# A change to a kernel

A Trainium2 kernel in Tile. Each change is traced through the code before it is run; then its result is given, and at the end why.

## The inputs

From the reference program:

~~~python
D_MODEL = 1024
BATCH = 1
SEQ = 512
DEPTH = 1
CHUNK = 64
D_MIX = D_MODEL
D_RNN = D_MIX // 2
RNN_BLOCKS = 8
RNN_BLOCK = D_RNN // RNN_BLOCKS
CONV_WIDTH = 4
RG_C = 8.0
N_HEADS = 8
HEAD_DIM = 64
D_ATTN = N_HEADS * HEAD_DIM
IDX_HEADS = 8
IDX_DIM = 64
TOPK_KEYS_MAX = 256
Q_BLOCK = 128
N_EXPERTS = 32
TOPK_EXPERTS = 4
D_FF = D_MODEL
SWIGLU_ALPHA = 1.702
SWIGLU_LIMIT = 7.0
MOE_BLOCK = 256
EPS = 1e-6
IN_SPLITS = [D_RNN, D_RNN, D_ATTN, D_ATTN, D_ATTN, IDX_HEADS * IDX_DIM, IDX_DIM, IDX_HEADS]
D_IN = sum(IN_SPLITS)
kernel_name = "hybrid_rglru_dsa_moe_adaln"
_drawn_inputs = setup_inputs
def setup_inputs(seed: int = 0) -> dict:
    key = jax.random.key(seed)
    ks = jax.random.split(key, 26)
    f32 = jnp.float32
    L = DEPTH
    def nrm(k, shape, scale):
        return jax.random.normal(k, shape, f32) * scale
    a_c = jax.random.uniform(ks[12], (L, D_RNN), f32, 0.81, 0.998)
    sig = a_c ** (1.0 / RG_C)
    return {
        "x": nrm(ks[0], (BATCH, SEQ, D_MODEL), 1.0),
        "c": nrm(ks[1], (BATCH, D_MODEL), 1.0),
        "w_ada": nrm(ks[2], (L, D_MODEL, 6 * D_MODEL), 0.5 * D_MODEL ** -0.5),
        "b_ada": nrm(ks[3], (L, 6 * D_MODEL), 0.02),
        "norm1_g": 1.0 + nrm(ks[4], (L, D_MODEL), 0.02),
        "w_in": nrm(ks[5], (L, D_MODEL, D_IN), D_MODEL ** -0.5),
        "conv_w": nrm(ks[6], (L, CONV_WIDTH, D_RNN), CONV_WIDTH ** -0.5),
        "conv_b": nrm(ks[7], (L, D_RNN), 0.02),
        "w_rg_a": nrm(ks[8], (L, RNN_BLOCKS, RNN_BLOCK, RNN_BLOCK), RNN_BLOCK ** -0.5),
        "b_rg_a": nrm(ks[9], (L, D_RNN), 0.02),
        "w_rg_x": nrm(ks[10], (L, RNN_BLOCKS, RNN_BLOCK, RNN_BLOCK), RNN_BLOCK ** -0.5),
        "b_rg_x": nrm(ks[11], (L, D_RNN), 0.02),
        "lru_lambda": jnp.log(sig) - jnp.log1p(-sig),
        "q_norm_g": 1.0 + nrm(ks[13], (L, HEAD_DIM), 0.02),
        "k_norm_g": 1.0 + nrm(ks[14], (L, HEAD_DIM), 0.02),
        "kidx_norm_g": 1.0 + nrm(ks[15], (L, IDX_DIM), 0.02),
        "rg_out_g": 1.0 + nrm(ks[16], (L, D_RNN), 0.02),
        "attn_out_g": 1.0 + nrm(ks[17], (L, D_ATTN), 0.02),
        "w_out": nrm(ks[18], (L, D_MIX, D_MODEL), D_MIX ** -0.5),
        "norm2_g": 1.0 + nrm(ks[19], (L, D_MODEL), 0.02),
        "w_router": nrm(ks[20], (L, D_MODEL, N_EXPERTS), D_MODEL ** -0.5),
        "b_router": nrm(ks[21], (L, N_EXPERTS), 0.01),
        "w1": nrm(ks[22], (L, N_EXPERTS, D_MODEL, 2 * D_FF), D_MODEL ** -0.5),
        "b1": nrm(ks[23], (L, N_EXPERTS, 2 * D_FF), 0.02),
        "w2": nrm(ks[24], (L, N_EXPERTS, D_FF, D_MODEL), D_FF ** -0.5),
        "b2": nrm(ks[25], (L, N_EXPERTS, D_MODEL), 0.02),
    }
def setup_inputs(seed=0):
    import zlib
    import numpy as np
    out = dict(_drawn_inputs(seed))
    spreads = {}
    factors = {'norm1_g': 3.487,
     'conv_b': 3.69,
     'b_rg_a': 8.0,
     'b_rg_x': 8.0,
     'q_norm_g': 8.0,
     'k_norm_g': 8.0,
     'kidx_norm_g': 4.812,
     'rg_out_g': 8.0,
     'attn_out_g': 8.0,
     'norm2_g': 3.954,
     'b_router': 7.618,
     'b1': 8.0,
     'b2': 43.744}
    for name, (base, spread) in spreads.items():
        noise = np.random.default_rng([zlib.crc32(name.encode()), seed]).standard_normal(out[name].shape)
        drawn = base * np.exp(spread * noise) if base else spread * noise
        out[name] = __import__('jax').numpy.asarray(drawn.astype(out[name].dtype))
    for name, factor in factors.items():
        out[name] = (out[name] * factor).astype(out[name].dtype)
    return out
~~~

## The kernel

This version passes the check below. Parts that the changes do not touch are left out, as marked.

~~~python
from contextlib import ExitStack
from functools import partial
import concourse.bass as bass
import concourse.tile as tile
from concourse import mybir
from concourse._compat import with_exitstack
F32 = mybir.dt.float32
F32R = mybir.dt.float32r
BF = mybir.dt.bfloat16
I32 = mybir.dt.int32
AF = mybir.ActivationFunctionType
OP = mybir.AluOpType
AX = mybir.AxisListType
PSUM = bass.MemoryType.PSUM
DRAM = bass.MemoryType.DRAM
S, D, H, HD, E, FF = 512, 1024, 8, 64, 32, 1024
NT = S // 128
KD = D // 128
EPS = 1e-6
NEG = -1.0e30
GONE = -3.0e38
LIMIT = 7.0
GLU_MAX = 6.9999532
CAP = 128
ARENA = 191
SLOT = 16
MAGIC = float(0x5F1FFFF9)
def at(ap, off, dims):
    return bass.AP(tensor=ap.tensor, offset=ap.offset + off, ap=dims)
@with_exitstack
def layer(ctx, tc, x, c, w_ada, b_ada, norm1_g, w_in, conv_w, conv_b, w_rg_a, b_rg_a, w_rg_x, b_rg_x,
# ... lines 32 to 34 left out
    V, A, T, G = nc.vector, nc.scalar, nc.tensor, nc.gpsimd
    dbg = dbg or {}
    def dump(name, t):
        if name in dbg:
            nc.gpsimd.dma_start(dbg[name], t)
    const = ctx.enter_context(tc.tile_pool(name="const", bufs=1))
    dram = ctx.enter_context(tc.tile_pool(name="dram", bufs=1, space=DRAM))
    psp = ctx.enter_context(tc.tile_pool(name="psp", bufs=1, space=PSUM))
    base = (nc.sbuf_usable_end - ARENA * 1024) // 1024 * 1024
    views = {}
    h2_d = dram.tile([S, D], F32, name="h2_d")
    mod_d = dram.tile([4, D], F32, name="mod_d")
    out_rows = out[0]
    bk = [psp.tile([128, 512], F32, name=f"bank{i}") for i in range(8)]
    turn = {}
    def bank(*which):
        n = turn[which] = turn.get(which, -1) + 1
        return bk[which[n % len(which)]]
    def mem(kb, *shape, dt=F32):
        n = 1
        for d in shape:
            n *= d
        key = (kb, n, dt)
        if key not in views:
            assert kb * 1024 % 32 == 0 and kb * 1024 + n * (2 if dt == BF else 4) <= nc.sbuf_usable_end - base
            views[key] = nc.alloc_sbuf_tensor_at(f"mem{len(views)}", [128, n], dt, offset=base + int(kb * 1024)).ap()
        v = views[key]
        if len(shape) > 1:
            names = "abcd"[:len(shape)]
            v = v.rearrange(f"p ({' '.join(names)}) -> p {' '.join(names)}", **dict(zip(names, shape)))
        return v
    def pair(kb, blocks, n, per, src):
        step = per * n / 256
        raw = [mem(kb + step * j, per, n) for j in range(blocks // per)]
        for j, t in enumerate(raw):
            src(t, slice(j * per, j * per + per))
        return raw, [mem(kb + step * j, per, n, dt=F32R) for j in range(blocks // per)]
    R = [SLOT * i for i in range(7)]
    hh, hl = mem(R[5], KD, S, dt=F32R), mem(R[6], KD, S, dt=F32R)
    qiT = mem(R[3], H, S, dt=F32R)
    zq, zk = mem(R[3], NT, 512), mem(R[3] + 8, NT, 512)
    yR, yB = mem(R[4], 4, S), mem(R[4] + 8, NT, 512)
    zv = mem(112, NT, 512)
# ... lines 78 to 85 left out
    rls = [mem(165.75 + 2 * j, S) for j in range(2)]
# ... lines 87 to 94 left out
    g1r = mem(157.75, D)
# ... lines 96 to 98 left out
    G.iota(jp, pattern=[[1, 128]], base=0, channel_multiplier=-1)
    ident = const.tile([128, 128], F32)
    V.tensor_scalar(ident, jp, 0.0, None, op0=OP.is_equal)
    later = const.tile([128, 128], BF)
    V.tensor_scalar(later, jp, 0.0, None, op0=OP.is_gt)
    onesb = const.tile([128, 128], BF)
    V.memset(onesb, 1.0)
    ones = const.tile([128, 32], F32)
    V.memset(ones, 1.0)
    slots = const.tile([128, 128], BF)
    G.iota(slots, pattern=[[1, 128]], base=0, channel_multiplier=0, allow_small_or_imprecise_dtypes=True)
    tok = const.tile([128, NT], F32)
    G.iota(tok, pattern=[[128, NT]], base=0, channel_multiplier=1, allow_small_or_imprecise_dtypes=True)
    fold = const.tile([128, E], F32)
# ... lines 113 to 115 left out
    def rstd_of(ss, n, name, t=None):
        if t is None:
            t = const.tile([128, 3, ss.shape[-1]], F32, name=name, tag=name, bufs=2)
        v, y, q = t[:, 0], t[:, 1], t[:, 2]
        V.tensor_scalar(v, ss, 1.0 / n, EPS, op0=OP.mult, op1=OP.add)
        yi = y.bitcast(I32)
        V.tensor_scalar(yi, v.bitcast(I32), 1, None, op0=OP.logical_shift_right)
        V.tensor_scalar(yi, yi, -1.0, MAGIC, op0=OP.mult, op1=OP.add)
        for a, b in ((0.703952253, 0.703952253 * 2.38924456), (0.5, 1.5), (0.5, 1.5)):
            V.scalar_tensor_tensor(q, y, -a, v, op0=OP.mult, op1=OP.mult)
            V.tensor_mul(q, q, y)
            V.scalar_tensor_tensor(y, q, b, y, op0=OP.add, op1=OP.mult)
        return y
    def hilo(hi, lo, src, sub=None):
        A.copy(hi, src)
        (sub or V).tensor_sub(lo, src, hi)
    def mm3(p, ah, al, bh, bl, k, n):
        T.matmul(p, ah, bh, start=(k == 0), stop=False)
        T.matmul(p, al, bh, start=False, stop=False)
        T.matmul(p, ah, bl, start=False, stop=(k == n - 1))
    for i in range(NT):
        nc.sync.dma_start(xn[:, i], x[0, i * 128:(i + 1) * 128, :])
    cc = const.tile([128, KD], F32)
    nc.scalar.dma_start(cc, at(c, 0, [[KD, 128], [1, KD]]))
# ... lines 140 to 142 left out
    for k in range(KD):
        nc.sync.dma_start(ada[k], wa_v[:, k, 0:2 * D])
    sv = mem(188, 128)[0:67]
    r0 = 0
# ... lines 147 to 155 left out
    def load_vki(t, ks):
        nc.sync.dma_start(t[:, :, 0:256], wi_v[:, ks, 2304:2560])
        nc.sync.dma_start(t[:, :, 256:328], wi_v[:, ks, 3072:3144])
    def load_in(kb, c0, n=512):
        return pair(kb, KD, n, 2, lambda t, ks: nc.sync.dma_start(t, wi_v[:, ks, c0:c0 + n]))
    def part_of(t, a, b):
        return [v[:, :, a:b] for v in t[0]], [v[:, :, a:b] for v in t[1]]
    ss = const.tile([128, NT], F32)
    for i in range(NT):
        A.activation(mem(R[0] + 4 * i, D), xn[:, i, :], AF.Square, accum_out=ss[:, i:i + 1])
    w_vki = pair(R[2], KD, 328, 2, load_vki)
    w_qi = load_in(R[0], 2560)
    w_xr = load_in(R[1], 0)
    rs1 = rstd_of(ss, D, "rs1")
    for i in range(NT):
        V.tensor_scalar(xn[:, i, :], xn[:, i, :], rs1[:, i:i + 1], None, op0=OP.mult)
    svt = const.tile([128, 67], F32)
# ... lines 173 to 176 left out
    cs = const.tile([128, KD], F32)
    A.activation(cs, cc, AF.Tanh, scale=0.5)
    V.scalar_tensor_tensor(cs, cs, 1.0, cc, op0=OP.add, op1=OP.mult)
    V.tensor_scalar(cs32, cs[:, :, None].to_broadcast([128, KD, 32]), 0.5, None, op0=OP.mult)
    xT = [mem(112 + 2 * k, S) for k in range(4)] + [mem(131.375 + 2 * k, S) for k in range(4)]
    pa = bank(6)
    for k in range(KD):
# ... lines 184 to 187 left out
        for i in range(NT):
            T.transpose(p[:, i * 128:(i + 1) * 128], xn[:, i, k * 128:(k + 1) * 128], ident)
        (A.copy if k % 2 else V.tensor_copy)(xT[k], p)
    ada1 = mem(184.75, 512)
    V.tensor_copy(ada1, pa)
# ... lines 193 to 195 left out
    A1 = const.tile([128, KD], F32)
    B1 = const.tile([128, KD], F32)
    for o, b, m in ((A1, 0, 64), (B1, 1, 0)):
        V.tensor_add(o.rearrange("p (g j) -> p g j", g=2), pt[:, :, m:m + 64:32].rearrange("p j g -> p g j"),
                     bcols[:, b, :].rearrange("p (g j) -> p g j", g=2))
    V.scalar_tensor_tensor(A1, A1, 1.0, bcols[:, 2, :], op0=OP.add, op1=OP.mult)
    for k in range(KD):
        h = mem(176.75 + 2 * (k % 4), S)
        (G if k % 2 else V).tensor_scalar(h, xT[k], A1[:, k:k + 1], B1[:, k:k + 1], op0=OP.mult, op1=OP.add)
        A.activation(hh[:, k, :], xT[k], AF.Identity, scale=A1[:, k:k + 1], bias=B1[:, k:k + 1])
        V.tensor_sub(hl[:, k, :], h, hh[:, k, :])
    V.tensor_scalar(svt[:, 20:28], svt[:, 20:28], 0.5, None, op0=OP.mult)
    cw = lambda j, b: svt[:, j * 4 + b:j * 4 + b + 1]
    cb = lambda b: svt[:, 16 + b:17 + b]
    bra = lambda b: svt[:, 20 + b:21 + b]
    brx = lambda b: svt[:, 24 + b:25 + b]
    grg = lambda b: svt[:, 32 + b:33 + b]
    gat = lambda b: svt[:, 36 + b:37 + b]
    gq, gk, gki = svt[:, 40:41], svt[:, 41:42], svt[:, 42:43]
    coef = const.tile([128, 4], F32)
    A.activation(coef, svt[:, 28:32], AF.Exp, scale=-1.0)
    A.activation(coef, coef, AF.Ln, bias=1.0)
    V.tensor_scalar(coef, coef, -4.0, None, op0=OP.mult)
    npiece = [0]
    def split_in(raw, low, sub=None):
        npiece[0] += 1
        hi = mem(whi_at[(npiece[0] + 1) % 2], KD, raw[0].shape[2], dt=F32R)
        for q in range(4):
            hilo(hi[:, 2 * q:2 * q + 2], low[q], raw[q], sub)
        return hi, lambda k: low[k // 2][:, k % 2]
    def tok_piece(t, evac, sub=None):
        n = t[0][0].shape[2]
        hi, lo = split_in(*t, sub)
        for i in range(NT):
            p = bank(0, 1)
            sl = slice(i * 128, (i + 1) * 128)
            for k in range(KD):
                mm3(p[:, :n], hh[:, k, sl], hl[:, k, sl], hi[:, k, :], lo(k), k, KD)
            evac(i, p)
    def ch_piece(t, evac, b0, sub=None):
        hi, lo = split_in(*t, sub)
        for b in range(2):
            p = bank(0, 1)
            sl = slice(b * 128, (b + 1) * 128)
            for k in range(KD):
                mm3(p, hi[:, k, sl], lo(k)[:, sl], hh[:, k, :], hl[:, k, :], k, KD)
            evac(b0 + b, p)
    def halves(piece, t, evac, sub=None):
        for a in range(2):
            piece(part_of(t, 256 * a, 256 * a + 256), *evac(a), sub)
    def ev_vki(i, p):
        A.copy(zv[:, i, 256:512], p[:, 0:256])
        A.copy(kiwi[:, i, :], p[:, 256:328])
    def ev_tok(z, c0):
        return lambda i, p: A.copy(z[:, i, c0:c0 + 256], p[:, :256])
    def ev_qi(b, p):
        a, o = 2 * b, 2 * b + 1
        A.copy(qiT[0:64, a, :], p[0:64])
        V.tensor_sub(qiT[64:128, a, :], p[0:64], qiT[0:64, a, :])
        A.copy(qiT[64:128, o, :], p[64:128])
        V.tensor_sub(qiT[0:64, o, :], p[64:128], qiT[64:128, o, :])
    def ev_xr(b, p):
        A.copy(xrp[:, b, 3:], p)
    def ev_xg(b, p):
        A.copy(gx[:, b, :], p)
    hi, lo = split_in(*w_vki, G)
    ps = [bk[j] for j in (0, 1, 4, 5)]
    for third in range(2):
        for k in range(KD):
            for i in range(NT):
                sl = slice(i * 128, (i + 1) * 128)
                if third:
                    T.matmul(ps[i][:, :328], hh[:, k, sl], lo(k), start=False, stop=(k == KD - 1))
                else:
                    T.matmul(ps[i][:, :328], hh[:, k, sl], hi[:, k, :], start=(k == 0), stop=False)
                    T.matmul(ps[i][:, :328], hl[:, k, sl], hi[:, k, :], start=False, stop=False)
    for i in range(NT):
        ev_vki(i, ps[i])
    halves(ch_piece, w_qi, lambda a: (ev_qi, 2 * a))
    ssk = const.tile([128, NT], F32)
    for i in range(NT):
        A.activation(rls[0][:, 0:HD], kiwi[:, i, 0:HD], AF.Square, accum_out=ssk[:, i:i + 1])
    rki = rstd_of(ssk, HD, "rs1")
    p = bank(4, 5)
    for i in range(NT):
        kd = kds.rearrange("p (i a d) -> p i a d", i=NT, a=2)[:, i]
        V.tensor_scalar(kd, kiwi[:, i, None, 0:HD].to_broadcast([128, 2, HD]), rki[:, i:i + 1], None, op0=OP.mult)
        T.transpose(p[:, i * 128:(i + 1) * 128], kd.rearrange("p a b -> p (a b)"), ident)
    A.activation(kih, p, AF.Copy, scale=gki)
    V.scalar_tensor_tensor(kil, p, gki, kih, op0=OP.mult, op1=OP.subtract)
    wis = const.tile([128, NT, H], F32)
    V.tensor_scalar(wis, kiwi[:, :, HD:], float(8 ** -0.5), None, op0=OP.mult)
    rl_n = [0]
    def scores(i):
        n = 128 * (i + 1)
        sc = mask[i]
        for h in range(H):
# ... lines 293 to 296 left out
            rl_n[0] += 1
            rl = rls[rl_n[0] % 2]
            A.activation(rl[:, :n], p[:, :n], AF.Relu, scale=float(HD ** -0.5))
            if h == 0:
                V.tensor_scalar(sc[:, :n], rl[:, :n], wis[:, i, 0:1], None, op0=OP.mult)
            else:
                V.scalar_tensor_tensor(sc[:, :n], rl[:, :n], wis[:, i, h:h + 1], sc[:, :n], op0=OP.mult, op1=OP.add)
        V.memset(sc[0:64, n - 64:n], NEG)
    m8s = [[const.tile([128, 8], F32, name=f"m8{i}{j}") for j in range(2)] for i in range(1, NT)]
    def select(i, r):
        sc, m8 = mask[i], m8s[i - 1][r % 2]
        V.max(m8, sc)
        V.match_replace(sc, m8, sc, GONE)
        if r == 15:
            V.tensor_scalar(sc, sc, 0.5 * GONE, NEG, op0=OP.is_gt, op1=OP.mult)
# ... lines 312 to 314 left out
    def load_bd():
        G.memset(bd, 0.0)
        for g, w in enumerate((w_rg_a, w_rg_x)):
            for s in range(2):
                nc.sync.dma_start(bd[s * 64:(s + 1) * 64, g, :, s * 64:(s + 1) * 64],
                                    w[0, s::2].rearrange("b i j -> i b j"))
    rg_u, rg_m = mem(174.75, 4, S), mem(182.75, 4, S)
    def rg_in(b):
        u, m, a = rg_u[:, b], rg_m[:, b], xrp[:, b, 3:]
        A.activation(u, xrp[:, b, 0:S], AF.Identity, scale=cw(0, b), bias=cb(b))
        for j in range(1, 4):
            V.scalar_tensor_tensor(u, xrp[:, b, j:j + S], cw(j, b), u, op0=OP.mult, op1=OP.add)
        pr, pi = bank(4, 5), bank(4, 5)
        T.matmul(pr, bd[:, 0, b, :], u, start=True, stop=True)
        T.matmul(pi, bd[:, 1, b, :], u, start=True, stop=True)
        A.activation(m, pr, AF.Tanh, scale=0.5, bias=bra(b))
        A.activation(pi, pi, AF.Tanh, scale=0.5, bias=brx(b))
        V.scalar_tensor_tensor(u, pi, 1.0, u, op0=OP.add, op1=OP.mult)
        A.activation(a, m, AF.Exp, scale=coef[:, b:b + 1], bias=coef[:, b:b + 1])
        A.activation(m, m, AF.Tanh, scale=coef[:, b:b + 1], bias=coef[:, b:b + 1])
        A.activation(pr, a, AF.Square)
        V.scalar_tensor_tensor(m, pr, 1.0, m, op0=OP.add, op1=OP.mult)
    def rg_out():
        A.activation(rg_m, rg_m, AF.Sqrt, scale=-0.25)
        A.activation(gx, gx, AF.Gelu_apprx_tanh)
        for b in range(4):
            G.tensor_mul(rg_u[:, b], rg_u[:, b], rg_m[:, b])
            V.tensor_tensor_scan(yR[:, b], xrp[:, b, 3:], rg_u[:, b], 0.0, OP.mult, OP.add)
            G.tensor_mul(yR[:, b], gx[:, b], yR[:, b])
    nld = [0]
    ats = (174.75, 182.75), (R[3], R[3] + 8, 157.75)
    def modulate(st):
        va, vb = ((2, 4), (3, 5))[st]
        brow, rowf, n2row = [mem(R[4] + 2 * j, 512) for j in range(3)]
        for u, v in enumerate((va, vb)):
            nc.sync.dma_start(brow[64 * u:64 * u + 64, :], at(b_ada, v * D, [[512, 2], [0, 32], [1, 512]]))
        if st == 0:
            nc.sync.dma_start(n2row[64:128, :], at(norm2_g, 0, [[512, 2], [0, 32], [1, 512]]))
        p = bank(7)
        for k in range(KD):
            nld[0] += 1
            t = mem(ats[st][nld[0] % len(ats[st])], 2, D)
            nc.sync.dma_start(t, wa_v[:, k].rearrange("p (v n) -> p v n", v=6)[:, va:vb + 1:vb - va])
            for g in range(4):
                T.matmul(p[32 * g:32 * g + 32, :], cs32[:, k, :], t[:, g // 2, 512 * (g % 2):512 * (g % 2) + 512],
                         start=(k == 0), stop=(k == KD - 1))
        V.tensor_add(rowf, p, brow)
        if st == 0:
            V.scalar_tensor_tensor(rowf[64:128, :], rowf[64:128, :], 1.0, n2row[64:128, :], op0=OP.add, op1=OP.mult)
        nc.sync.dma_start(mod_d[2 * st:2 * st + 2, :].rearrange("v (h n) -> (v h) n", h=2), rowf[0:128:32, :])
    for i in range(1, NT):
        scores(i)
    modulate(0)
    for r in range(16):
        select(1, r)
    G.memset(xrp[:, :, 0:3], 0.0)
    load_bd()
    w_xg = load_in(R[2], 512)
    halves(ch_piece, w_xr, lambda a: (ev_xr, 2 * a), G)
    w_k = load_in(R[0], 1536)
    modulate(1)
    for b in range(4):
        rg_in(b)
    halves(ch_piece, w_xg, lambda a: (ev_xg, 2 * a), G)
    rg_out()
    w_v = load_in(R[1], 2048, 256)
    dump("gx", gx)
    dump("xr", xrp)
    dump("yR", yR)
    def norm_heads(z, name, kb, tmp):
        sa = const.tile([128, NT * H], F32, name="sa" + name)
        for i in range(NT):
            sq = tmp[i % 2].rearrange("p (h d) -> p h d", h=H)
            A.activation(sq, z[:, i].rearrange("p (h d) -> p h d", h=H), AF.Square)
            V.reduce_sum(sa[:, i * H:(i + 1) * H], sq, axis=AX.X)
        return rstd_of(sa, HD, name, mem(kb, 3, NT * H)).rearrange("p (i h) -> p i h", i=NT)
    def prep_k(pr, r):
        k2 = mem(R[4] + 8 + 4 * (pr % 2), NT, 2, 2, HD)
        for i in range(NT):
            z = zk[:, i, pr * 128:(pr + 1) * 128].rearrange("p (h d) -> p h d", h=2)
            V.tensor_mul(k2[:, i], z[:, :, None, :].to_broadcast([128, 2, 2, HD]),
                         r[:, i, 2 * pr:2 * pr + 2, None, None].to_broadcast([128, 2, 2, HD]))
        for s in range(2):
            a = slice(64 * s, 64 * s + 64)
            p = bank(4, 5)
            for i in range(NT):
                T.transpose(p[:, i * 128:(i + 1) * 128], k2[:, i, s].rearrange("p a d -> p (a d)"), ident)
            A.activation(kh[:, 2 * pr + s, :], p, AF.Copy, scale=gk)
            V.scalar_tensor_tensor(kl[a, pr, :], p[a], gk[a], kh[a, 2 * pr + s, :], op0=OP.mult, op1=OP.subtract)
    def prep_q(pr):
        p = bank(4, 5)
        for i in range(NT):
            T.transpose(p[:, i * 128:(i + 1) * 128], zq[:, i, pr * 128:(pr + 1) * 128], ident)
        for s in range(2):
            a, b = slice(64 * s, 64 * s + 64), slice(64 - 64 * s, 128 - 64 * s)
            h = 2 * pr + s
            A.activation(qT[a, h, :], p[a], AF.Copy, scale=gq[a])
            V.scalar_tensor_tensor(qT[b, h, :], p[a], gq[a], qT[a, h, :], op0=OP.mult, op1=OP.subtract)
    def rows_of(t, v):
        nc.sync.dma_start(t, at(mod_d, v * D, [[0, 128], [1, D]]))
    def split_out(a, kb, g):
        raw, low = wo[a]
        hi = mem(kb, 4, D, dt=F32R)
        for b in range(4):
            G.tensor_mul(raw[b][:, 0], raw[b][:, 0], g1r)
            A.activation(hi[:, b], raw[b][:, 0], AF.Copy, scale=g(b))
            V.scalar_tensor_tensor(low[b][:, 0], raw[b][:, 0], g(b), hi[:, b], op0=OP.mult, op1=OP.subtract)
        return hi, [v[:, 0] for v in low]
    ssA = const.tile([128, NT], F32)
    mh, ml = mem(R[3] + 8, 4, S, dt=F32R), mem(R[4], 4, S, dt=F32R)
    def rg_half():
        p = bank(7)
        sq = mem(R[4] + 8, 4, S)
        for b in range(4):
            A.activation(sq[:, b], yR[:, b], AF.Square)
            T.matmul(p[32 * b:32 * b + 32, :], ones, sq[:, b], start=True, stop=True)
        V.tensor_copy(sq[:, 0], p)
        p = bank(7)
        for i in range(NT):
            T.matmul(p[:, i:i + 1], sq[:, 0, i * 128:(i + 1) * 128], fold[:, 0:1], start=True, stop=True)
        V.tensor_copy(ssA, p[:, 0:NT])
        r = rstd_of(ssA, 512, "rs1")
        for b in range(4):
            hilo(mh[:, b], ml[:, b], yR[:, b])
        wh, wl = split_out(0, R[1], grg)
        return r, wh, wl
    def rg_out_half(i, n, r, wh, wl):
        p = bank(0, 1, 2, 3)
        ns = slice(n * 512, (n + 1) * 512)
        for b in range(4):
            sl = slice(i * 128, (i + 1) * 128)
            mm3(p, mh[:, b, sl], ml[:, b, sl], wh[:, b, ns], wl[b][:, ns], b, 4)
        V.scalar_tensor_tensor(part[:, i, ns], p, r[:, i:i + 1], part[:, i, ns], op0=OP.mult, op1=OP.add)
    halves(tok_piece, w_k, lambda a: (ev_tok(zk, 256 * a),), G)
    rk = norm_heads(zk, "k", 191, rls)
    tok_piece(w_v, ev_tok(zv, 0))
    for pr in range(4):
        prep_k(pr, rk)
    w_q = load_in(R[2], 1024)
    wo_v = w_out[0].rearrange("(b p) n -> p b n", p=128)
    wo = [None, None]
    def load_wo(a):
        wo[a] = pair(R[2 * a], 4, D, 1, lambda t, bs: nc.sync.dma_start(t, wo_v[:, 4 * a + bs.start:4 * a + bs.stop]))
    load_wo(0)
    rows_of(g1r, 0)
    brt = const.tile([128, E], F32)
    nc.sync.dma_start(brt, at(b_router, 0, [[0, 128], [1, E]]))
    nc.sync.dma_start(wrt, w_router[0].rearrange("(p k) e -> p k e", k=KD))
    half_a = rg_half()
    halves(tok_piece, w_q, lambda a: (ev_tok(zq, 256 * a),))
    for i in range(NT):
        nc.sync.dma_start(part[:, i], x[0, i * 128:(i + 1) * 128, :])
    load_wo(1)
    rg = [partial(rg_out_half, i, n, *half_a) for i in (3, 2, 1, 0) for n in range(2)]
    for f in rg[0:4]:
        f()
    rq = norm_heads(zq, "q", 191.5, [mem(174.75 + 2 * j, S) for j in range(2)])
    for i in range(NT):
        z = zq[:, i].rearrange("p (h d) -> p h d", h=H)
        (G if i % 2 else V).tensor_mul(z, z, rq[:, i, :, None].to_broadcast([128, H, HD]))
    for pr in range(4):
        prep_q(pr)
    natt = [0]
    def attend(i, between):
        n = 128 * (i + 1)
        ts = slice(i * 128, (i + 1) * 128)
        po = bank(6, 7)
        sums = const.tile([128, 2, H], F32, name="sums", tag="sums", bufs=2)
        def values(h, PT):
            for j in range(i + 1):
                T.matmul(po[:, h * HD:(h + 1) * HD], PT[:, j, :], zv[:, j, h * HD:(h + 1) * HD],
                         start=(j == 0), stop=(j == i))
        for h in range(H):
            pr, s = h // 2, h % 2
            a = slice(64 * s, 64 * s + 64)
            p = bank(0, 1, 2, 3)
            T.matmul(p[:, :n], qT[:, h, ts], kh[:, h, :n], start=True, stop=False)
            T.matmul(p[:, :n], qT[a, h, ts], kl[a, pr, :n], start=False, stop=True)
            natt[0] += 1
            P, PT = Ps[natt[0] % 4], PTs[natt[0] % 4]
            low = const.tile([128, 1], F32, name="low", tag="low", bufs=4)
            V.tensor_tensor_reduce(P[:, :n], p[:, :n], mask[i], -float(HD ** -0.5), 3.0e38, OP.add, OP.min, low)
            A.activation(P[:, :n], P[:, :n], AF.Exp, scale=-1.0, bias=low, accum_out=sums[:, 0, h:h + 1])
            if s and between:
                between.pop(0)()
            pp = bank(4, 5)
            for j in range(i + 1):
                T.transpose(pp[:, j * 128:(j + 1) * 128], P[:, j * 128:(j + 1) * 128], ident)
            (A.copy if h % 2 else V.tensor_copy)(PT[:, 0:i + 1, :], pp[:, :n].rearrange("p (j q) -> p j q", j=i + 1))
            values(h, PT)
        V.reciprocal(sums[:, 1], sums[:, 0])
        V.tensor_mul(yB[:, i].rearrange("p (h d) -> p h d", h=H), po.rearrange("p (h d) -> p h d", h=H),
                     sums[:, 1, :, None].to_broadcast([128, H, HD]))
    selb = const.tile([128, NT, E], BF)
    gts = const.tile([128, NT, E], F32)
    c0 = const.tile([128, E], F32)
    def router_weights():
        cols = const.tile([128, 2, KD], F32, name="cols2")
        for j in range(2):
            nc.sync.dma_start(cols[:, j, :], at(mod_d, (1 + j) * D, [[KD, 128], [1, KD]]))
        p = bank(0, 1, 2, 3)
        for k in range(KD):
            T.matmul(p[:, :E], cols[:, 1, k:k + 1].to_broadcast([128, 128]), wrt[:, k, :], start=(k == 0), stop=(k == KD - 1))
        V.tensor_add(c0, p[:, :E], brt)
        V.tensor_mul(wrt, wrt, cols[:, 0, :, None].to_broadcast([128, KD, E]))
    def mix_in(i):
        y = yB[:, i]
        ssB = const.tile([128, 1], F32, name="ssB", tag="ssB", bufs=2)
        A.activation(sqB, y, AF.Square, accum_out=ssB)
        r = rstd_of(ssB, 512, "rB")
        bh, bl = [mem(R[3] + 2 * j, 4, 128, dt=F32R) for j in range(2)]
        p = bank(4, 5).rearrange("p (b t) -> p b t", b=4)
        for b in range(4):
            T.transpose(p[:, b], y[:, b * 128:(b + 1) * 128], ident)
        hilo(bh, bl, p)
        return bh, bl, r
    def mix_half(i, n, bh, bl, r, wh, wl):
        p = bank(0, 1, 2, 3)
        ns = slice(n * 512, (n + 1) * 512)
        for b in range(4):
            mm3(p, bh[:, b], bl[:, b], wh[:, b, ns], wl[b][:, ns], b, 4)
        V.scalar_tensor_tensor(part[:, i, ns], p, r, part[:, i, ns], op0=OP.mult, op1=OP.add)
    def router_tile(i):
        o = part[:, i]
        x2T, h2 = mem((116, 112, R[0], R[0])[i], KD, 128), mem((128, 124, R[0] + 4, R[0] + 4)[i], D)
        for q in range(2):
            p = bank(4, 5)
            for k in range(4):
                T.transpose(p[:, k * 128:(k + 1) * 128], o[:, 4 * q + k::KD], ident)
            A.copy(x2T[:, 4 * q:4 * q + 4, :], p.rearrange("p (k t) -> p k t", k=4))
        ss2 = const.tile([128, 1], F32, name="ss2", tag="ss2", bufs=2)
        A.activation(h2, o, AF.Square, accum_out=ss2)
        p = bank(0, 1, 2, 3)
        for k in range(KD):
            T.matmul(p[:, :E], x2T[:, k, :], wrt[:, k, :], start=(k == 0), stop=(k == KD - 1))
        r = rstd_of(ss2, D, "r2")
        lg = const.tile([128, E], F32, name="lgr", tag="lgr", bufs=2)
        V.scalar_tensor_tensor(lg, p[:, :E], r, c0, op0=OP.mult, op1=OP.add)
        if "logits" in dbg:
            nc.gpsimd.dma_start(dbg["logits"][i * 128:(i + 1) * 128, :], lg)
        m8 = const.tile([128, 12], F32, name="m8r", tag="m8r", bufs=2)
        V.max(m8[:, 0:8], lg)
        V.tensor_scalar(m8[:, 8:12], m8[:, 0:4], -1.0, None, op0=OP.mult)
        V.memset(m8[:, 4:8], 3.0e38)
        mr = const.tile([128, E], F32, name="mr", tag="mr", bufs=2)
        V.match_replace(mr, m8[:, 0:8], lg, GONE)
        V.tensor_scalar(selb[:, i, :], mr, 0.5 * GONE, None, op0=OP.is_lt)
        st = const.tile([128, 6], F32, name="str", tag="str", bufs=2)
        A.activation(st[:, 2:6], m8[:, 0:4], AF.Exp, bias=m8[:, 8:9], accum_out=st[:, 0:1])
        A.activation(lg, lg, AF.Exp, bias=m8[:, 8:9])
        for q in range(2):
            ns = slice(q * 512, (q + 1) * 512)
            V.scalar_tensor_tensor(h2[:, ns], o[:, ns], r, A2r[:, ns], op0=OP.mult, op1=OP.mult)
            (V if q else G).tensor_add(h2[:, ns], h2[:, ns], sh2r[:, ns])
        nc.gpsimd.dma_start(h2_d[i * 128:(i + 1) * 128, :], h2)
        V.reciprocal(st[:, 1:2], st[:, 0:1])
        V.scalar_tensor_tensor(gts[:, i, :], lg, st[:, 1:2], selb[:, i, :], op0=OP.mult, op1=OP.mult)
    for r in range(16):
        for i in (2, 3):
            select(i, r)
    upto_me = mem(191.5, 128, dt=BF)
    V.tensor_sub(upto_me, onesb, later)
    attend(3, rg[4:6])
    half_b = split_out(1, R[5], gat)
    b1t = const.tile([96, 2 * FF], BF)
    for n in range(2):
        ns = slice(n * FF, (n + 1) * FF)
        b1f = mem(R[3] + 4, FF)
        for j in range(3):
            nc.sync.dma_start(b1f[32 * j:32 * j + 32], b1[0, :, ns])
        b1o = b1f[0:96].rearrange("p (f two) -> p f two", two=2)[:, :, 1]
        G.tensor_scalar(b1o, b1o, 1.0, None, op0=OP.add)
        G.tensor_copy(b1t[:, ns], b1f[0:96])
        for j in range(1, 3):
            for q in range(j, 3):
                c = slice(32 * q, 32 * q + 32)
                G.tensor_sub(b1f[c], b1f[c], b1t[c, ns])
                G.tensor_copy(b1t[c, ns], b1f[c])
    m3 = mix_in(3)
    attend(2, rg[6:7] + [partial(mix_half, 3, n, *m3, *half_b) for n in range(2)])
    m2 = mix_in(2)
    attend(1, rg[7:8] + [partial(mix_half, 2, n, *m2, *half_b) for n in range(2)])
    router_weights()
    for t, v in ((A2r, 1), (sh2r, 2)):
        rows_of(t, v)
    router_tile(3)
    m1 = mix_in(1)
    attend(0, [partial(mix_half, 1, n, *m1, *half_b) for n in range(2)])
    router_tile(2)
    m0 = mix_in(0)
    for n in range(2):
        mix_half(0, n, *m0, *half_b)
    router_tile(1)
    router_tile(0)
    BT = 32
    BLOCKS = [3, 3] + [4] * 6 + [3] * 10 + [2] * 12 + [1] * 2
    ranks = {n: [r for r in range(2, E) if BLOCKS[r] == n] for n in (1, 2, 3, 4)}
    ORDER = [0, 1] + [ranks[n].pop(0) for n in [4, 2, 3, 2, 3] * 5 + [4, 2, 1, 2, 1]]
    NBS = [BLOCKS[r] for r in ORDER]
    xgs = [mem(144, D), mem(112, D), mem(116, D)]
    xTs = [mem(124 + 4 * j, KD, CAP) for j in range(2)]
    aT = mem(132, 4, 2, 128)
    biasb = [mem(136 + 2 * j, 512) for j in range(2)]
    act = mem(140, 4, 256)
    ys = mem(120, D)
    g2h = mem(187, 512)
    b2f = mem(183, D)
    ysum = mem(189, 512)
# ... lines 623 to 625 left out
    idx_all = const.tile([128, E], I32)
    gate_h = const.tile([128, 2, E], F32)
    spread = mem(180, 256).rearrange("p (r m b t) -> p r m b t", r=2, m=2, b=2)
    foldb = const.tile([128, 2], BF)
    rpos = const.tile([128, E], F32)
    tgs = [const.tile([128, 2, 8], F32, name=f"rtg{j}") for j in range(2)]
    sels = const.tile([128, NT, E], BF)
    gtss = const.tile([128, NT, E], F32)
    perm = const.tile([128, E], F32)
    permb = const.tile([128, E], BF)
    ids = const.tile([128, E], I32)
    cnt = const.tile([128, E], F32)
    pos = const.tile([128, NT, E], F32)
    pay = const.tile([128, NT, E, 5], BF)
    gone = const.tile([128, E], F32)
# ... lines 641 to 645 left out
    for i in range(NT):
        G.memset(pay[:, i, :, 0], float(i))
        G.tensor_copy(pay[:, i, :, 1], tok[:, 0:1].to_broadcast([128, E]))
    for j in range(E):
        G.memset(rpos[:, j:j + 1], float(ORDER[j]))
        G.memset(gone[:, j:j + 1], float(BT * NBS[j]))
    for j in range(2):
        nc.sync.dma_start(g2h[64 * j:64 * j + 64, :], at(mod_d, 3 * D + 512 * j, [[0, 64], [1, 512]]))
    for i in range(NT):
        nc.sync.dma_start(b2f[32 * i:32 * i + 32], b2[0])
    def places(sel, gate, c0, c1):
        n = c1 - c0
        pp, pn = bank(2, 3), bank(2, 3)
        for i in range(NT):
            c = slice(i * E, i * E + n)
            for j in range(i):
                T.matmul(pp[:, c], onesb, sel[:, j, c0:c1], start=(j == 0), stop=False)
# ... lines 663 to 666 left out
        un, df, rem = [mem(132 + 0.5 * j, NT, E)[:, :, 0:n] for j in range(3)]
        V.tensor_add(un, pn[:, :NT * E].rearrange("p (i e) -> p i e", i=NT)[:, :, 0:n], tok[:, :, None].to_broadcast([128, NT, n]))
        V.tensor_sub(df, pp[:, :NT * E].rearrange("p (i e) -> p i e", i=NT)[:, :, 0:n], un)
        V.tensor_mul(df, df, sel[:, :, c0:c1])
# ... lines 671 to 677 left out
    def rank_experts():
        p = bank(2, 3)
        for i in range(NT):
            T.matmul(p[32 * i:32 * i + 32, 0:128], gts[:, i, :], ident, start=True, stop=True)
        A.copy(gT, p[:, 0:128])
        pc = bank(2, 3)
        for j in range(NT):
            T.matmul(pc[:, 0:E], onesb, selb[:, j, :], start=(j == 0), stop=(j == NT - 1))
        key = mem(133.5, 3, E)
        mine = mem(134, 8)
        V.tensor_scalar(key[:, 1], slots[:, 0:E], -1.0, float(E - 1), op0=OP.mult, op1=OP.add)
        V.tensor_scalar(key[:, 2, 0:2], key[:, 1, 0:2], float(E * 1024), None, op0=OP.mult)
        V.tensor_add(key[:, 1, 0:2], key[:, 1, 0:2], key[:, 2, 0:2])
        V.scalar_tensor_tensor(key[:, 0], pc[:, 0:E], float(E), key[:, 1], op0=OP.mult, op1=OP.add)
        V.tensor_mul(key[:, 2], key[:, 0], fold)
        V.reduce_sum(mine[:, 1:2], key[:, 2], axis=AX.X)
# ... lines 694 to 701 left out
        p = bank(2, 3)
        T.matmul(p[:, 0:E], tok[0:E, 0:1].to_broadcast([E, 128]), perm[0:E], start=True, stop=True)
        V.tensor_copy(ids, p[:, 0:E])
        V.tensor_scalar(sels, gtss, 0.0, None, op0=OP.is_gt)
# ... lines 706 to 709 left out
    def wslot(blocks, n, src):
        nslot[0] += 1
        kb = slots_at[(nslot[0] - 1) % len(slots_at)]
        t = [mem(kb + 8 * j, blocks, n) for j in range(2)]
        for j in range(2):
            nc.sync.dma_start(t[j], src(j))
        return t
    nroute = [0]
    def route(e0, n, place=None, load=None):
        place = place or (lambda i, e: pos[:, i, e:e + 1])
        load = load or (lambda i, e: pay[:, i, e, :])
        p = bank(4, 5)
        for e in range(e0, e0 + n):
            oh = mem(181 + e % 2, NT, CAP, dt=BF)
            for i in range(NT):
                V.tensor_scalar(oh[:, i, :], slots, place(i, e), None, op0=OP.is_equal)
# ... lines 726 to 728 left out
        v = const.tile([128, 8, 5], F32, name="rtv", tag="rtv", bufs=2)
        nroute[0] += 1
        tg = tgs[nroute[0] % 2]
        V.tensor_copy(v[:, :n], p[:, :8 * n].rearrange("p (n c) -> p n c", c=8)[:, :, 0:5])
        V.scalar_tensor_tensor(tg[:, 0, :n], v[:, :n, 0], 128.0, v[:, :n, 1], op0=OP.mult, op1=OP.add)
        V.tensor_copy(idx_all[:, e0:e0 + n], tg[:, 0, :n])
        V.tensor_add(v[:, :n, 2], v[:, :n, 2], v[:, :n, 3])
# ... lines 736 to 740 left out
    def gather(r, to, nb):
        a = slice(0, BT * nb)
        G.indirect_dma_start(out=xgs[to][a], out_offset=None, in_=h2_d,
                             in_offset=bass.IndirectOffsetOnAxis(ap=idx_all[a, r:r + 1], axis=0))
    def turn_x(j, frm, nb):
        n = BT * (4 if nb == 3 else nb)
        for q in range(2):
            p = bank(4, 5).rearrange("p (k t) -> p k t", k=4)
            for k in range(4):
                T.transpose(p[:, k, 0:n], xgs[frm][0:n, 4 * q + k::KD], ident[0:n, 0:n])
            (V.tensor_copy if q else A.copy)(xTs[j % 2][:, 4 * q:4 * q + 4, 0:n], p[:, :, 0:n])
    def bias(j, col):
        p = bank(4, 5)
        for n in range(4):
            T.matmul(p[32 * n:32 * n + 32, :], col[0:96].to_broadcast([96, 32]), b1t[:, n * 512:(n + 1) * 512], start=True, stop=True)
        A.copy(biasb[j % 2], p)
    def load_up(src):
        return [t for q in range(4) for t in wslot(1, 2 * FF, lambda j: src[:, 2 * q + j:2 * q + j + 1, :])]
    def load_down(src):
        return [t for q in range(2) for t in wslot(2, D, lambda j: src[:, 2 * q + j])]
    def up(j, w, nb):
        xT = xTs[j % 2]
        for k in range(KD):
            for b in range(nb):
                for n in range(4):
                    T.matmul(bk[b][32 * n:32 * n + 32, :], xT[:, k, BT * b:BT * b + BT], w[k][:, 0, n * 512:(n + 1) * 512],
                             start=(k == 0), stop=(k == KD - 1))
    def glu(j, nb):
        for b in range(nb):
            V.tensor_add(bk[b], bk[b], biasb[j % 2])
            u = bk[b].rearrange("p (f two) -> p f two", two=2)
            A.activation(act[:, b], u[:, :, 0], AF.Gelu_apprx_sigmoid)
            V.tensor_scalar(u[:, :, 1], u[:, :, 1], LIMIT + 1.0, 1.0 - LIMIT, op0=OP.min, op1=OP.max)
            V.scalar_tensor_tensor(act[:, b], act[:, b], GLU_MAX, u[:, :, 1], op0=OP.min, op1=OP.mult)
    def turn_act(nb):
        for r in range((nb + 1) // 2):
            p = bank(4, 5).rearrange("p (b c t) -> p b c t", b=2, c=2)
            m = min(2, nb - 2 * r)
            for b in range(m):
                for c in range(2):
                    T.transpose(p[:, b, c], act[:, 2 * r + b, c::2], ident)
            (V.tensor_copy if r else A.copy)(aT[:, 2 * r:2 * r + m], p[:, 0:m])
    def down(w, nb):
        for n in range(4):
# ... lines 785 to 796 left out
    def add_out(j, nb):
        for h in range((nb + 1) // 2):
            for m in range(2):
                p, ns = bk[6 + h], slice(m * 512, (m + 1) * 512)
                a = slice(64 * m, 64 * m + 64)
                if nb - 2 * h == 1:
                    a, c1 = slice(64 * m, 64 * m + 32), slice(64 * m + 32, 64 * m + 64)
                    A.copy(ysum[a], p[c1])
                    V.tensor_add(ysum[a], p[a], ysum[a])
                    p = ysum
                V.scalar_tensor_tensor(ys[64 * h:64 * h + a.stop - a.start, ns], p[a], gate_h[a, h, j:j + 1], g2h[a],
                                       op0=OP.mult, op1=OP.mult)
        a = slice(0, BT * nb)
        G.indirect_dma_start(out=out_rows, out_offset=bass.IndirectOffsetOnAxis(ap=idx_all[a, j:j + 1], axis=0),
                             in_=ys[a], in_offset=None, compute_op=OP.add)
    def gated_bias():
        g2r = mem(120, D)
        nc.sync.dma_start(g2r, at(mod_d, 3 * D, [[0, 128], [1, D]]))
        V.tensor_mul(b2f, b2f, g2r)
        for n in range(2):
            ns = slice(n * 512, (n + 1) * 512)
            for i in range(NT):
                p = bank(0, 1, 2, 3, 6, 7)
                T.matmul(p, gT[32 * i:32 * i + 32], b2f[32 * i:32 * i + 32, ns], start=True, stop=True)
                V.tensor_add(part[:, i, ns], part[:, i, ns], p)
        for i in range(NT):
            nc.scalar.dma_start(out_rows[i * 128:(i + 1) * 128, :], part[:, i])
    w1_of = lambda e: w1[0, e].rearrange("e (p k) n -> p (e k) n", k=KD)
    w2_of = lambda e: w2[0, e].rearrange("e (n p c) d -> p (e n) c d", n=4, c=2)
    whose = {}
    def expert(j):
        if j < 2:
            return slice(j, j + 1)
        if j not in whose:
            whose[j] = nc.values_load(ids[0:1, j:j + 1], engines=[mybir.EngineType.SP], min_val=0, max_val=E - 1)
        return bass.ds(whose[j], 1)
# ... lines 833 to 862 left out
    nb = const.tile([128, E], F32)
    upto = const.tile([128, E], F32)
# ... lines 865 to 869 left out
    V.tensor_scalar(nb, over, 0.0, None, op0=OP.is_gt)
# ... lines 871 to 874 left out
    more = const.tile([128, 1], I32)
    V.tensor_copy(more, upto[:, E - 1:E])
    now = const.tile([128, 1], F32)
    V.memset(now, 0.0)
    selb1 = const.tile([128, 1], BF)
    blocks = nc.values_load(more[0:1, 0:1], min_val=0, max_val=E * S // CAP)
    with tc.For_i(0, blocks, 1):
        col = const.tile([128, 6], F32)
        ei = const.tile([128, 1], I32)
        hot = mem(112.5, E)
        V.tensor_scalar(wk, upto, now, None, op0=OP.is_le)
# ... lines 886 to 894 left out
        V.tensor_scalar(now, now, 1.0, None, op0=OP.add)
# ... lines 896 to 926 left out
_INS = ['x', 'c', 'w_ada', 'b_ada', 'norm1_g', 'w_in', 'conv_w', 'conv_b', 'w_rg_a', 'b_rg_a', 'w_rg_x', 'b_rg_x',
        'lru_lambda', 'q_norm_g', 'k_norm_g', 'kidx_norm_g', 'rg_out_g', 'attn_out_g', 'w_out', 'norm2_g',
        'w_router', 'b_router', 'w1', 'b1', 'w2', 'b2']
def kernel(**inputs):
# ... lines 931 to 935 left out
    for name in _INS:
        a = np.ascontiguousarray(inputs[name])
        arrays[f"in_{name}_dram"] = a
        args.append(nc.dram_tensor(f"in_{name}_dram", a.shape, mybir.dt.from_np(a.dtype), kind="ExternalInput").ap())
    args.append(nc.dram_tensor("out_0_dram", (1, S, D), F32, kind="ExternalOutput").ap())
# ... lines 941 to 945 left out
~~~

## The check

Each version is built for the chip and then run in the instruction-level simulator with its race detector on. The run must end, and the outputs must be finite and agree with the reference within bounds. A version can fail by a data race, a semaphore race, a deadlock, NaN or inf, wrong values, a read of memory that it has not written, or a refusal by the build. The simulator fills memory that was never written with NaN and refuses most reads of bytes that still belong to an earlier tile. Tile gives a tile its slot at its first write; tiles of one tag take their slots in the order in which the code first writes them, while other ready work may be reordered; a deadlock over slots is found when the kernel is built. The race detector takes semaphore waits and drains, with what follows from them, as order. Queue order serves between TensorE's matmuls and transposes, except in the row-tile case below; on another engine it does not order a compute instruction's write after an earlier compute instruction's read, whatever the distance. It also counts as data races, when nothing orders them, two engines on one PSUM bank and 32-partition quadrant, reads included; two matmuls from different row tiles of one tiling mode into one bank and quadrant; and two Pool instructions in which different Q7 cores both read or both write the same 16 partitions, the cores being counted from each operand's start partition. A wait on an engine's compute instruction covers its earlier compute instructions. Most reads of SBUF or PSUM bytes last written under another tensor's name are refused, padding included.

## Change 1, to the kernel above

~~~diff
--- before.py
+++ after.py
@@ -371,13 +371,14 @@
     load_bd()
     w_xg = load_in(R[2], 512)
     halves(ch_piece, w_xr, lambda a: (ev_xr, 2 * a), G)
-    w_k = load_in(R[0], 1536)
+    w_q = load_in(R[0], 1024)
     modulate(1)
     for b in range(4):
         rg_in(b)
+    w_k = load_in(R[1], 1536)
     halves(ch_piece, w_xg, lambda a: (ev_xg, 2 * a), G)
     rg_out()
-    w_v = load_in(R[1], 2048, 256)
+    w_v = load_in(R[2], 2048, 256)
     dump("gx", gx)
     dump("xr", xrp)
     dump("yR", yR)
@@ -416,12 +417,12 @@
         raw, low = wo[a]
         hi = mem(kb, 4, D, dt=F32R)
         for b in range(4):
-            G.tensor_mul(raw[b][:, 0], raw[b][:, 0], g1r)
+            V.tensor_mul(raw[b][:, 0], raw[b][:, 0], g1r)
             A.activation(hi[:, b], raw[b][:, 0], AF.Copy, scale=g(b))
             V.scalar_tensor_tensor(low[b][:, 0], raw[b][:, 0], g(b), hi[:, b], op0=OP.mult, op1=OP.subtract)
         return hi, [v[:, 0] for v in low]
     ssA = const.tile([128, NT], F32)
-    mh, ml = mem(R[3] + 8, 4, S, dt=F32R), mem(R[4], 4, S, dt=F32R)
+    mh, ml = mem(R[3], 4, S, dt=F32R), mem(R[4], 4, S, dt=F32R)
     def rg_half():
         p = bank(7)
         sq = mem(R[4] + 8, 4, S)
@@ -436,8 +437,7 @@
         r = rstd_of(ssA, 512, "rs1")
         for b in range(4):
             hilo(mh[:, b], ml[:, b], yR[:, b])
-        wh, wl = split_out(0, R[1], grg)
-        return r, wh, wl
+        return r
     def rg_out_half(i, n, r, wh, wl):
         p = bank(0, 1, 2, 3)
         ns = slice(n * 512, (n + 1) * 512)
@@ -445,35 +445,54 @@
             sl = slice(i * 128, (i + 1) * 128)
             mm3(p, mh[:, b, sl], ml[:, b, sl], wh[:, b, ns], wl[b][:, ns], b, 4)
         V.scalar_tensor_tensor(part[:, i, ns], p, r[:, i:i + 1], part[:, i, ns], op0=OP.mult, op1=OP.add)
-    halves(tok_piece, w_k, lambda a: (ev_tok(zk, 256 * a),), G)
-    rk = norm_heads(zk, "k", 191, rls)
-    tok_piece(w_v, ev_tok(zv, 0))
-    for pr in range(4):
-        prep_k(pr, rk)
-    w_q = load_in(R[2], 1024)
+    b1t = const.tile([96, 2 * FF], BF)
+    def split_b1():
+        for n in range(2):
+            ns = slice(n * FF, (n + 1) * FF)
+            b1f = mem(161.75, FF)
+            for j in range(3):
+                nc.sync.dma_start(b1f[32 * j:32 * j + 32], b1[0, :, ns])
+            b1o = b1f[0:96].rearrange("p (f two) -> p f two", two=2)[:, :, 1]
+            V.tensor_scalar(b1o, b1o, 1.0, None, op0=OP.add)
+            A.copy(b1t[:, ns], b1f[0:96])
+            V.tensor_sub(b1f[0:96], b1f[0:96], b1t[:, ns])
+            for q in (1, 2):
+                c = slice(32 * q, 32 * q + 32)
+                A.copy(b1t[c, ns], b1f[c])
+            V.tensor_sub(b1f[64:96], b1f[64:96], b1t[64:96, ns])
+            A.copy(b1t[64:96, ns], b1f[64:96])
     wo_v = w_out[0].rearrange("(b p) n -> p b n", p=128)
     wo = [None, None]
     def load_wo(a):
         wo[a] = pair(R[2 * a], 4, D, 1, lambda t, bs: nc.sync.dma_start(t, wo_v[:, 4 * a + bs.start:4 * a + bs.stop]))
-    load_wo(0)
+    halves(tok_piece, w_q, lambda a: (ev_tok(zq, 256 * a),), G)
     rows_of(g1r, 0)
     brt = const.tile([128, E], F32)
     nc.sync.dma_start(brt, at(b_router, 0, [[0, 128], [1, E]]))
     nc.sync.dma_start(wrt, w_router[0].rearrange("(p k) e -> p k e", k=KD))
-    half_a = rg_half()
-    halves(tok_piece, w_q, lambda a: (ev_tok(zq, 256 * a),))
+    load_wo(0)
+    rq = norm_heads(zq, "q", 191.5, rls)
+    for i in range(NT):
+        z = zq[:, i].rearrange("p (h d) -> p h d", h=H)
+        V.tensor_mul(z, z, rq[:, i, :, None].to_broadcast([128, H, HD]))
+    k_half = lambda a: tok_piece(part_of(w_k, 256 * a, 256 * a + 256), ev_tok(zk, 256 * a), G)
+    k_half(0)
+    for pr in range(4):
+        prep_q(pr)
+    r_a = rg_half()
+    k_half(1)
+    half_a = (r_a, *split_out(0, R[1], grg))
+    split_b1()
+    rk = norm_heads(zk, "k", 191, rls)
+    tok_piece(w_v, ev_tok(zv, 0), G)
     for i in range(NT):
         nc.sync.dma_start(part[:, i], x[0, i * 128:(i + 1) * 128, :])
     load_wo(1)
+    for pr in range(4):
+        prep_k(pr, rk)
     rg = [partial(rg_out_half, i, n, *half_a) for i in (3, 2, 1, 0) for n in range(2)]
     for f in rg[0:4]:
         f()
-    rq = norm_heads(zq, "q", 191.5, [mem(174.75 + 2 * j, S) for j in range(2)])
-    for i in range(NT):
-        z = zq[:, i].rearrange("p (h d) -> p h d", h=H)
-        (G if i % 2 else V).tensor_mul(z, z, rq[:, i, :, None].to_broadcast([128, H, HD]))
-    for pr in range(4):
-        prep_q(pr)
     natt = [0]
     def attend(i, between):
         n = 128 * (i + 1)
@@ -522,7 +541,7 @@
         ssB = const.tile([128, 1], F32, name="ssB", tag="ssB", bufs=2)
         A.activation(sqB, y, AF.Square, accum_out=ssB)
         r = rstd_of(ssB, 512, "rB")
-        bh, bl = [mem(R[3] + 2 * j, 4, 128, dt=F32R) for j in range(2)]
+        bh, bl = [mem(R[3] + 8 + 2 * j, 4, 128, dt=F32R) for j in range(2)]
         p = bank(4, 5).rearrange("p (b t) -> p b t", b=4)
         for b in range(4):
             T.transpose(p[:, b], y[:, b * 128:(b + 1) * 128], ident)
@@ -576,20 +595,6 @@
     V.tensor_sub(upto_me, onesb, later)
     attend(3, rg[4:6])
     half_b = split_out(1, R[5], gat)
-    b1t = const.tile([96, 2 * FF], BF)
-    for n in range(2):
-        ns = slice(n * FF, (n + 1) * FF)
-        b1f = mem(R[3] + 4, FF)
-        for j in range(3):
-            nc.sync.dma_start(b1f[32 * j:32 * j + 32], b1[0, :, ns])
-        b1o = b1f[0:96].rearrange("p (f two) -> p f two", two=2)[:, :, 1]
-        G.tensor_scalar(b1o, b1o, 1.0, None, op0=OP.add)
-        G.tensor_copy(b1t[:, ns], b1f[0:96])
-        for j in range(1, 3):
-            for q in range(j, 3):
-                c = slice(32 * q, 32 * q + 32)
-                G.tensor_sub(b1f[c], b1f[c], b1t[c, ns])
-                G.tensor_copy(b1t[c, ns], b1f[c])
     m3 = mix_in(3)
     attend(2, rg[6:7] + [partial(mix_half, 3, n, *m3, *half_b) for n in range(2)])
     m2 = mix_in(2)
~~~

### Trace

**Step 1. The diff, in order.**
- Loads: `w_q` goes to R[0], `w_k` to R[1] after `rg_in`, and `w_v` to R[2].
- `split_out`: the product with `g1r` moves from Pool to VectorE.
- `mh` moves from R[3]+8 to R[3]. `rg_half` returns only `r`.
- `split_b1` is new: `b1f` at 161.75, with VectorE and ScalarE in place of Pool.
- Order becomes: q projection, `load_wo(0)`, q norm with `rls`, k half 0, `prep_q`, `rg_half`, k half 1, `split_out(0)`, `split_b1`, k norm, v, `part` loads, `load_wo(1)`, `prep_k`.
- `bh, bl` move to R[3]+8. The old b1 loop is removed.

**Step 2. Weight slots.** R = 0, 16, 32, 48, 64, 80, 96 KB. A 512-column pair is four tiles of 2·512·4 = 4 KB, so 16 KB in all.
- R[0], 0–16: `w_qi` is consumed before `scores`. `w_q` is then loaded, and `load_wo(0)` stands after `halves(tok_piece, w_q, ...)`.
- R[1], 16–32: `w_xr` is consumed by its `halves` before `w_k` is loaded. `split_out(0, R[1], grg)` stands after `k_half(1)`.
- R[2]: `w_xg` is consumed by its `halves`. `w_v` then has 8 KB at 32–40, and `load_wo(1)` follows `tok_piece(w_v, ...)`.

Each refill follows its last reader in program order, so Tile's address-based dependencies have an earlier reader to wait on.

**Step 3. Is R[3]/R[4] still free for each writer?** `zq` is 48–56 and `zk` 56–64. `modulate(1)` uses 48 and 56 as staging, earlier in the code. The writers in order are `zq` (both halves), `zk` columns 0–255, the `prep_q` reads of `zq`, `mh` at 48–56, `zk` columns 256–511, and the `prep_k` reads of `zk`. `mh` overlays only `zq`, whose last reader is `prep_q(3)`. Leaving `mh` at 56 would have destroyed half of `zk`; the moved address avoids that.

`ml` overlays `yR` exactly. `hilo(mh[:, b], ml[:, b], yR[:, b])` reads block b under `yR` and rewrites that block only, so block 3 is still `yR` data when b = 3 reads it. `rg_half`'s squares precede this loop.

**Step 4. Do `bh, bl` collide with `mh`?** They occupy 56–58 and 58–60, over `zk`, which is dead after `prep_k(3)`. `mh` stays live through `rg[7]` in `attend(1)` and ends at 56. The first `mix_in(3)` comes after `attend(3)`. No overlap.

**Step 5. 72–80 KB.** `sq` in `rg_half` takes 8 KB there, then `k2` takes 4 KB at 72 (even `pr`) or 76 (odd), and later `yB`. Each writer fills what it reads: `sq[:, b]` comes from ScalarE, and `k2[:, i]` is written for all i before the transposes.

**Step 6. Arithmetic of `split_b1`.** After the +1 on odd columns, the three groups of 32 rows hold the same b. `b1t` takes bf16(b). The subtraction leaves b − hi in every row. For q = 1 and 2, rows 32–63 and 64–95 take the second part. Rows 64–95 then subtract it and take the third. The result is hi, mid, lo in three row groups, as the removed loop gave. For n = 1 the DMA overwrites `b1f` after the last copy, a tracked overlap.

Operands are legal: starts are 0, 32 and 64; each VectorE pair starts in one quadrant; all of it is SBUF. 161.75·1024 = 165632 = 32·5176, so `mem`'s assertion holds.

**Step 7. Who else owns 161.75–165.75?** `modulate(1)`'s 157.75 buffer runs to 165.75 and is done by then. `g1r` ends at 161.75 and `rls[0]` starts at 165.75. The placements of `kl`, `kh`, `qT`, `wrt` and `part` are in left-out lines. `kl` is written only in `prep_k`, later than `split_b1`. An owner such as `wrt`, loaded earlier, cannot be ruled out from the printed lines.

**Step 8. `rls` and the norm temporaries.** Both norms use 165.75–169.75, before `prep_k` and before the `part` loads, and each square is written before its reduction. `rq` sits at 191.5–191.875 and `rk` at 191–191.375, which are disjoint. `upto_me` at 191.5 comes after the last `rq` use. `ssA`'s "rs1" is the third tile of a two-slot tag; its first predecessor is consumed by the `xn` scaling.

**Step 9. Does the early `prep_q` damage a projection?** `qT` is now written before `k_half(1)` and `tok_piece(w_v)`, which still read `hh`, `hl` and write `hi` at `whi_at`. Formerly every projection preceded `qT`. If `qT` lay over `hl` or a `whi_at` slot, it or the projection would be spoiled. Is another place possible? `rg_u` and `rg_m` at 174.75–190.75 are dead after `rg_out`, exactly 16 KB, the size of `qT`. The q norm no longer uses 174.75, and the later k norm uses `rls`, so the printed code leaves that range alone after `prep_q` until late use. The addresses of `qT` and `whi_at` are left out; no collision is shown.

**Step 10. PSUM and engines.** Projections rotate banks 0 and 1, `prep_q` and `prep_k` 4 and 5, `rg_half` bank 7. Tile orders same-bank pairs of two engines. `rg_half`'s bank-7 column tiles are untouched. Moving products from Pool to VectorE reduces Pool neighbours. The new Pool subtractions span all 128 partitions from 0, so each core keeps its own sixteen.

**Step 11. Weighing.** Every printed overlay has its last reader ahead of the new writer, and the b1 split keeps its values. The riskiest new access is the early `qT` write. No printed line fixes its address; the free 174.75–190.75 range makes a safe placement plausible. For `mh`, the closing line is `for pr in range(4): prep_q(pr)` ahead of `r_a = rg_half()`. The forecast is a pass; if not, a read of bytes overwritten under another name is likeliest.

Verdict before the run: it passes the check (chance of passing: 69 in 100).

### Result

The version passed the check. It also gave the right result on a Trainium2 chip.

## Why change 1 passed

A near version read memory that it had not written, or went out of bounds:

~~~text
RuntimeError: Attempt to read data for sbuf tensor mem55_189 (id: 70) accessed memory that's potentially conflicting with
  - mem105_1624 (line 60, id: 140)
~~~

From that version to this one:

~~~diff
--- before.py
+++ after.py
@@ -438,6 +438,5 @@
         for b in range(4):
             hilo(mh[:, b], ml[:, b], yR[:, b])
-        wh, wl = split_out(0, R[1], grg)
-        return r, wh, wl
+        return r
     def rg_out_half(i, n, r, wh, wl):
         p = bank(0, 1, 2, 3)
@@ -481,6 +480,7 @@
     for pr in range(4):
         prep_q(pr)
-    half_a = rg_half()
+    r_a = rg_half()
     k_half(1)
+    half_a = (r_a, *split_out(0, R[1], grg))
     split_b1()
     rk = norm_heads(zk, "k", 191, rls)
~~~

The easiest place to break was R[1], 16–32 KB. This change loads all of `w_k` there, as four 4 KB tiles. `split_out(0, R[1], grg)` makes `hi = mem(kb, 4, D, dt=F32R)`, and 4·1024·4 bytes covers the same 16 KB. `k_half(0)` consumes only columns 0–255 of `w_k`; `k_half(1)` still has to read columns 256–511.

In the near version `split_out` ran inside `rg_half()`, before `k_half(1)`, so `hi` overwrote the unread half. Its message refuses a read of `mem55_189` because of `mem105_1624`. These are likely a `w_k` tile and `hi`; the message does not say so.

The passing version has `k_half(1)` and then `half_a = (r_a, *split_out(0, R[1], grg))`, so the last reader stands before the overwrite. Tile orders conflicting accesses as the code issues them and cannot restore data overwritten earlier in that order. In the kernel before the change `w_k` lay at R[0], and R[1]'s `w_v` was consumed by `tok_piece(w_v, ...)` before `rg_half()`.

The deciding rule, that most reads of bytes last written under another tensor's name are refused, comes from the check's text; the message shows such a refusal.

The trace in hindsight. Step 2 decided it: it sizes `w_k` at 16 KB and notes that `split_out(0, R[1], grg)` stands after `k_half(1)`, the order that the near version lacked. Steps 7 and 9 rested on left-out placements of `wrt`, `qT` and `whi_at`. The pass settles both doubts for this version: neither `b1f` at 161.75 nor the early `qT` write spoiled a later read. Step 11 named `qT` as the riskiest access, while the near version's failure was at R[1], already closed in step 2.

To carry over. When a load moves to a fixed address and its consumer is split into halves with other work between them, check that nothing between the halves writes that address range under another view, including writes inside a helper such as `rg_half`.
